# A change to a kernel

A Trainium2 kernel in Tile. Each change is traced through the code before it is run; then its result is given, and at the end why.

## The inputs

From the reference program:

~~~python
D_MODEL = 1024
BATCH = 1
SEQ = 2048
DEPTH = 1
CTX_LEN = 256
GRID_W = 64
W_CONV = D_MODEL
W_LRU = D_MODEL
LRU_BLOCKS = 8
LRU_BW = W_LRU // LRU_BLOCKS
CONV_A_WIDTH = 3
CONV_B_WIDTH = 4
LRU_C = 8.0
RMS_EPS = 1e-6
PROJ_WIDTHS = (W_CONV, W_CONV, W_CONV, W_CONV, W_LRU, W_LRU, D_MODEL, D_MODEL)
SPLIT_POINTS = tuple(int(v) for v in np.cumsum(PROJ_WIDTHS)[:-1])
D_IN = int(sum(PROJ_WIDTHS))
kernel_name = "hybrid_shortconv_rglru_dit_block"
_drawn_inputs = setup_inputs
def setup_inputs(seed: int = 0) -> dict:
    key = jax.random.key(seed)
    ks = jax.random.split(key, 20)
    f32 = jnp.float32
    nrm = lambda k, shape, s: jax.random.normal(k, shape, f32) * s
    x = nrm(ks[0], (BATCH, SEQ, D_MODEL), 1.0)
    c = nrm(ks[1], (BATCH, D_MODEL), 1.0)
    ctx = nrm(ks[2], (BATCH, CTX_LEN, D_MODEL), 1.0)
    c_ctx = nrm(ks[3], (D_MODEL,), 1.0)
    w_ada = nrm(ks[4], (DEPTH, D_MODEL, 3 * D_MODEL), D_MODEL ** -0.5)
    b_ada = nrm(ks[5], (DEPTH, 3 * D_MODEL), 0.02)
    norm_g = 1.0 + nrm(ks[6], (DEPTH, D_MODEL), 0.05)
    w_in = nrm(ks[7], (DEPTH, D_MODEL, D_IN), D_MODEL ** -0.5)
    conv3_w = nrm(ks[8], (DEPTH, CONV_A_WIDTH, W_CONV), CONV_A_WIDTH ** -0.5)
    conv4_w = nrm(ks[9], (DEPTH, CONV_B_WIDTH, W_LRU), CONV_B_WIDTH ** -0.5)
    conv4_b = nrm(ks[10], (DEPTH, W_LRU), 0.02)
    lru_wr = nrm(ks[11], (DEPTH, 2, LRU_BLOCKS, LRU_BW, LRU_BW), LRU_BW ** -0.5)
    lru_br = nrm(ks[12], (DEPTH, 2, W_LRU), 0.02)
    lru_wi = nrm(ks[13], (DEPTH, 2, LRU_BLOCKS, LRU_BW, LRU_BW), LRU_BW ** -0.5)
    lru_bi = nrm(ks[14], (DEPTH, 2, W_LRU), 0.02)
    a_pow = jax.random.uniform(ks[15], (DEPTH, 2, W_LRU), f32, 0.9, 0.999)
    base = a_pow ** (1.0 / LRU_C)
    lru_lambda = jnp.log(base) - jnp.log1p(-base)
    w_out_a = nrm(ks[16], (DEPTH, W_CONV, D_MODEL), W_CONV ** -0.5)
    w_out_b = nrm(ks[17], (DEPTH, W_LRU, D_MODEL), W_LRU ** -0.5)
    w_o = nrm(ks[18], (DEPTH, D_MODEL, D_MODEL), D_MODEL ** -0.5)
    final_g = 1.0 + nrm(ks[19], (D_MODEL,), 0.05)
    return {"x": x, "c": c, "ctx": ctx, "c_ctx": c_ctx, "w_ada": w_ada, "b_ada": b_ada,
            "norm_g": norm_g, "w_in": w_in, "conv3_w": conv3_w, "conv4_w": conv4_w,
            "conv4_b": conv4_b, "lru_wr": lru_wr, "lru_br": lru_br, "lru_wi": lru_wi,
            "lru_bi": lru_bi, "lru_lambda": lru_lambda, "w_out_a": w_out_a,
            "w_out_b": w_out_b, "w_o": w_o, "final_g": final_g}
def setup_inputs(seed=0):
    import zlib
    import numpy as np
    out = dict(_drawn_inputs(seed))
    spreads = {}
    factors = {'ctx': 10.762, 'lru_br': 26.868, 'lru_bi': 8.0}
    for name, (base, spread) in spreads.items():
        noise = np.random.default_rng([zlib.crc32(name.encode()), seed]).standard_normal(out[name].shape)
        drawn = base * np.exp(spread * noise) if base else spread * noise
        out[name] = __import__('jax').numpy.asarray(drawn.astype(out[name].dtype))
    for name, factor in factors.items():
        out[name] = (out[name] * factor).astype(out[name].dtype)
    return out
~~~

## The kernel

This version passes the check below.

~~~python
from contextlib import ExitStack
import concourse.bass as bass
import concourse.tile as tile
from concourse import mybir
from concourse._compat import with_exitstack
F32 = mybir.dt.float32
F32R = mybir.dt.float32r
AF = mybir.ActivationFunctionType
ALU = mybir.AluOpType
PSUM = bass.MemoryType.PSUM
P = 128
D = 1024
K = D // P
SEQ = 2048
CTX = 256
T = 512
NT = SEQ // T
ROW = 64
EPS = 1e-6
PARAMS = (("g", K), ("bada", 3 * K), ("w3", 3 * K), ("w4", 4 * K), ("b4", K), ("br", 2 * K),
          ("bi", 2 * K), ("lam", 2 * K), ("fg", K), ("c", K), ("cc", K))
NPAR = sum(n for _, n in PARAMS)
@with_exitstack
def trunk(ctx: ExitStack, tc: tile.TileContext, par, eye2, xT, ctxT, wada, wgate, crow, win, woa, wob, wo, lru, out):
    nc = tc.nc
    act, dve, pe = nc.scalar, nc.vector, nc.tensor
    A = act.activation
    def load(dst, src):
        nc.sync.dma_start(out=dst, in_=src)
    def stt(o, a, s, b, op0, op1, **kw):
        dve.scalar_tensor_tensor(o, a, s, b, op0=op0, op1=op1, **kw)
    M, AD, SU = ALU.mult, ALU.add, ALU.subtract
    ps = ctx.enter_context(tc.tile_pool(name="ps", bufs=6, space=PSUM))
    bd = ctx.enter_context(tc.tile_pool(name="bd", bufs=2, space=PSUM))
    cst = ctx.enter_context(tc.tile_pool(name="cst", bufs=1))
    big = ctx.enter_context(tc.tile_pool(name="big", bufs=4))
    wp = ctx.enter_context(tc.tile_pool(name="wp", bufs=2))
    def acc(name):
        return ps.tile([P, T], F32, tag="acc", name=name)
    h_dram = tc.dram_tile([2, P, K, T], F32, name="h_dram")
    pk_dram = tc.dram_tile([K, 2, P, 3, T], F32, name="pk_dram")
    yl_dram = tc.dram_tile([K, NT, P, T], F32, name="yl_dram")
    pa_dram = tc.dram_tile([K, NT, P, T], F32, name="pa_dram")
    ctx.enter_context(tc.manual_schedule())
    pr = cst.tile([P, NPAR], F32, name="pr")
    load(pr, par)
    eye = cst.tile([2, 2], F32, name="eye")
    load(eye, eye2)
    pv, o = {}, 0
    for nme, n in PARAMS:
        pv[nme] = pr[:, o:o + n]
        o += n
    def col(nme, j):
        return pv[nme][:, j:j + 1]
    ones = cst.tile([P, P], F32, name="ones")
    dve.memset(ones, 1.0)
    epsd = cst.tile([P, 1], F32, name="epsd")
    dve.memset(epsd, EPS)
    sc = cst.tile([P, K, 2], F32, name="sc")
    A(sc[:, :, 0], pv["c"], AF.Sigmoid)
    A(sc[:, :, 1], pv["cc"], AF.Sigmoid)
    dve.tensor_mul(sc[:, :, 0], sc[:, :, 0], pv["c"])
    dve.tensor_mul(sc[:, :, 1], sc[:, :, 1], pv["cc"])
    ns = cst.tile([P, 2 * K], F32, name="ns")
    hs = cst.tile([P, 2 * K], F32, name="hs")
    st = cst.tile([P, K, 2], F32, name="st")
    ab = cst.tile([P, 2, 2, K], F32, name="ab")
    gate = cst.tile([P, K], F32, name="gate")
    order = []
    for hf in range(2):
        for c in range(K):
            order += [win[4 * K + c], win[2 * K + c], win[c], win[K + c], win[3 * K + c]]
        order += [win[6 * K + d] for d in range(K)]
        order += [woa[d] for d in range(K)]
    for hf in range(2):
        order += [win[5 * K + c] for c in range(K)]
        order += [win[7 * K + d] for d in range(K)]
        order += [wob[d] for d in range(K)]
        order += [wo[d] for d in range(K)]
    raws, parts, special = {}, {}, {}
    def fetch(i):
        if i < len(order) and i not in raws:
            raws[i] = wp.tile([P, K, P], F32, tag="wr", name=f"wr{i}")
            load(raws[i], order[i])
    def split(i):
        if i >= len(order):
            return
        fetch(i)
        if i in special:
            hi, lo = special[i]()
        else:
            hi = wp.tile([P, K, P], F32R, tag="wh", name=f"wh{i}")
            lo = wp.tile([P, K, P], F32R, tag="wl", name=f"wl{i}")
        A(hi, raws[i], AF.Copy)
        dve.tensor_sub(lo, raws[i], hi)
        parts[i] = (hi, lo)
        fetch(i + 1)
    def gemm(dst, w, x, passes=(0, 1, 2), ks=range(K)):
        (wh, wl), (xh, xl) = w, x
        for j in passes:
            a, b = ((wh, xh), (wl, xh), (wh, xl))[j]
            for k in ks:
                pe.matmul(dst, a[:, k, :], b[:, k, :], start=j == 0 and k == 0, stop=j == 2 and k == K - 1)
    def unit(i, t, x, mid=None):
        a = acc(f"a{i}_{t}")
        if mid:
            gemm(a, parts[i], x[t], (0,))
            mid()
            gemm(a, parts[i], x[t], (1, 2))
        else:
            gemm(a, parts[i], x[t])
        return a
    def rsq(dst, ss, tmp):
        A(dst, ss, AF.Ln, bias=epsd, scale=1.0 / D)
        A(dst, dst, AF.Exp, scale=-0.5)
        stt(tmp, dst, -0.5 / D, dst, M, M)
        stt(tmp, ss, D * EPS, tmp, AD, M)
        stt(dst, tmp, 1.5, dst, AD, M)
    def bcast_sum(src):
        a = acc("ss")
        n = src.shape[-1]
        pe.matmul(a[:, :n], ones, src, start=True, stop=True)
        return a[:, :n]
    def pq(tag, name, dt=F32R):
        return big.tile([P, K, T], dt, tag=tag, name=name)
    def pair(tag, name):
        return [(pq(tag, f"{name}{t}h"), pq(tag, f"{name}{t}l")) for t in range(2)]
    lag = []
    def flush():
        while lag:
            lag.pop(0)()
    def put(dst, k, x):
        hi, lo = dst[0][:, k, :], dst[1][:, k, :]
        A(hi, x, AF.Copy)
        lag.append(lambda: dve.tensor_sub(lo, x, hi))
    def put_h(dst, k, x):
        hi, lo = dst[0][:, k, :], dst[1][:, k, :]
        b = ab[:, 0, 1, k:k + 1]
        A(hi, x, AF.Identity, bias=b)
        lag.append(lambda: stt(lo, x, b, hi, AD, SU))
    def mod(x, rs, k, v=0):
        stt(x, x, ab[:, v, 0, k:k + 1], rs, M, M)
    hT = pair("P", "hA")
    cxs = ExitStack()
    cx = cxs.enter_context(tc.tile_pool(name="cx", bufs=1))
    hc = cx.tile([P, K, CTX], F32, name="hc")
    xs = [pq("Q", f"xs{t}", F32) for t in range(2)]
    qt = pq("Q", "qt", F32)
    rss = [qt[:, 0, :], qt[:, 1, :], qt[:, 2, :CTX]]
    w23 = []
    def square(x, n, key, j):
        sq = qt[:, key:K:K - 1 - key, :n] if j == 0 else qt[:, 3 + 2 * (j % 2):5 + 2 * (j % 2), :n]
        A(sq, x[:, 2 * j:2 * j + 2, :], AF.Square)
        return sq
    def sums(x, n, key):
        s2 = square(x, n, key, 0)
        for j in range(1, K // 2):
            dve.tensor_add(s2, s2, square(x, n, key, j))
        dve.tensor_add(rss[key], rss[key], qt[:, K - 1, :n])
    def newton(key, n, b):
        tmp_, r = qt[:, K - 1, :n], rss[key]
        stt(tmp_, r, -0.5 / D, r, M, M)
        stt(tmp_, b, D * EPS, tmp_, AD, M)
        stt(r, tmp_, 1.5, r, AD, M)
    def hmod(t, *ks):
        for k in ks:
            mod(xs[t][:, k, :], rss[t], k)
    def hput(t, *ks):
        for k in ks:
            put_h(hT[t], k, xs[t][:, k, :])
    def los(n):
        for _ in range(n):
            lag.pop(0)()
    def rln(key, b):
        A(rss[key], b, AF.Ln, bias=epsd, scale=1.0 / D)
        A(rss[key], rss[key], AF.Exp, scale=-0.5)
    def hcmod(k):
        mod(hc[:, k, :], rss[2], k, 1)
        A(hc[:, k, :], hc[:, k, :], AF.Identity, bias=ab[:, 1, 1, k:k + 1])
    def wdest(j):
        def f():
            if not w23:
                w23.append(pq("Q", "w23"))
            return [w23[0][:, :, (2 * j + h) * P:(2 * j + h + 1) * P] for h in range(2)]
        return f
    def wdest4():
        w = pq("Q", "w4x")
        return w[:, :, 0:P], w[:, :, P:2 * P]
    special[2], special[3], special[4] = wdest(0), wdest(1), wdest4
    with tc.tile_pool(name="s0", bufs=1) as s0:
        wcs = {}
        def xload(t):
            for j in range(2):
                k = slice(j * K // 2, (j + 1) * K // 2)
                load(xs[t][:, k, :], xT[t, :, k, :])
        def wload(m, mid=None):
            wcs[m] = s0.tile([P, K, 4 * P], F32, tag="wc", name=f"wc{m}", bufs=2)
            for j in range(2):
                k = slice(j * K // 2, (j + 1) * K // 2)
                load(wcs[m][:, k, :], wada[m, :, k, :])
                if mid and j == 0:
                    xload(0)
        wload(0)
        wload(1, "x0")
        lam = pv["lam"]
        t0 = s0.tile([P, 2 * K], F32, name="t0")
        t1 = s0.tile([P, 2 * K], F32, name="t1")
        q = s0.tile([P, 2 * K], F32, name="q")
        stt(t0, lam, -1.0, lam, M, ALU.max)
        A(t0, t0, AF.Exp, scale=-1.0)
        dve.tensor_scalar(q, t0, 2.0, None, op0=AD)
        dve.reciprocal(q, q)
        dve.tensor_mul(q, q, t0)
        dve.tensor_mul(t0, q, q)
        dve.memset(t1, 1.0 / 19)
        for j in range(17, 0, -2):
            dve.tensor_mul(t1, t1, t0)
            dve.tensor_scalar(t1, t1, 1.0 / j, None, op0=AD)
        dve.tensor_mul(t1, t1, q)
        dve.tensor_scalar(q, lam, -1.0, 0.0, op0=M, op1=ALU.max)
        stt(t1, t1, 2.0, q, M, AD)
        dve.tensor_scalar(ns, t1, -8.0, None, op0=M)
        dve.tensor_scalar(hs, t1, 4.0, None, op0=M)
        rows = {}
        def matvec(m, ks=range(K)):
            if 0 in ks:
                rows[m] = acc(f"row{m}")[:2, :]
            for k in ks:
                pe.matmul(rows[m], sc[:, k, :], wcs[m][:, k, :], start=k == 0, stop=k == K - 1)
        def evac(m):
            r = rows[m]
            rows[m] = s0.tile([2, 4 * P], F32, tag="rows", name=f"rows{m}", bufs=2)
            A(rows[m], r, AF.Copy)
        def turn(m):
            mv = bd.tile([P, T], F32, tag="bd", name="mods")[:, :8].rearrange("p (a j v) -> p a j v", a=2, j=2)
            for a in range(2):
                for j in range(2):
                    q_ = (2 * a + j) * P
                    pe.matmul(mv[:, a, j, :], rows[m][:, q_:q_ + P], eye, start=True, stop=True)
            k = 2 * m
            for v in range(2):
                s_, b_ = ab[:, v, 0, k:k + 2], ab[:, v, 1, k:k + 2]
                dve.tensor_add(s_, mv[:, 0, :, v], pv["bada"][:, K + k:K + k + 2])
                dve.tensor_add(b_, mv[:, 1, :, v], pv["bada"][:, k:k + 2])
                stt(s_, s_, 1.0, pv["g"][:, k:k + 2], AD, M)
        matvec(0)
        wload(2)
        evac(0)
        sums(xs[0], T, 0)
        matvec(1, range(4))
        turn(0)
        matvec(1, range(4, 6))
        b0 = bcast_sum(rss[0])
        rln(0, b0)
        matvec(1, range(6, K))
        wload(3)
        fetch(0)
        fetch(1)
        load(hc, ctxT)
        xload(1)
        evac(1)
        newton(0, T, b0)
        matvec(2, range(5))
        turn(1)
        matvec(2, range(5, K))
        hmod(0, 0, 1)
        hput(0, 0, 1)
        hmod(0, 2, 3)
        evac(2)
        hput(0, 2, 3)
        los(4)
        matvec(3, range(4))
        turn(2)
        matvec(3, range(4, K))
        hmod(0, 4, 5)
        split(0)
        hput(0, 4, 5)
        los(2)
        split(1)
        evac(3)
        sums(hc, CTX, 2)
        aL, aG = acc("aL"), acc("aG")
        k6, k8 = range(6), range(6, K)
        def lg(p_, ks):
            for i, a in enumerate((aL, aG)):
                gemm(a, parts[i], hT[0], (p_,), ks)
        lg(0, k6)
        turn(3)
        hmod(0, 6, 7)
        hput(0, 6, 7)
        los(2)
    lg(1, k6)
    b2 = bcast_sum(rss[2])
    lg(0, k8)
    lg(1, k8)
    lg(2, range(K))
    for half in range(2):
        base = half * 7 * K
        ya = []
        with tc.tile_pool(name=f"lp{half}", bufs=1) as lp:
            def lt(tag, bufs=1, shape=(P, T), dt=F32):
                return lp.tile(list(shape), dt, tag=tag, name=tag, bufs=bufs)
            def scan(o, a, u, init):
                dve.tensor_tensor_scan(o, a, u, init, op0=M, op1=AD)
            wrs = {}
            def bd_fetch(c):
                if c < K:
                    wrs[c] = lt("br", 1, (P, 4, P))
                    load(wrs[c], lru[c])
            bd_fetch(0)
            def step(c):
                S = {}
                i0 = base + 5 * c
                def bd_split():
                    S["bw"] = lt("bh", 1, (P, 4, P), F32R), lt("bl", 1, (P, 4, P), F32R)
                    A(S["bw"][0], wrs[c], AF.Copy)
                    dve.tensor_sub(S["bw"][1], wrs[c], S["bw"][0])
                    bd_fetch(c + 1)
                def conv4(a, xc, r):
                    A(xc, a, AF.Identity, scale=col("w4", 2 * K + c), bias=col("b4", c))
                    av = a.rearrange("p (g r) -> p g r", r=r)
                    xv = xc.rearrange("p (g r) -> p g r", r=r)
                    stt(xv[:, :, 2:], av[:, :, :r - 2], col("w4", c), xv[:, :, 2:], M, AD)
                    stt(xv[:, :, 1:], av[:, :, :r - 1], col("w4", K + c), xv[:, :, 1:], M, AD)
                    stt(xv[:, :, :r - 1], av[:, :, 1:], col("w4", 3 * K + c), xv[:, :, :r - 1], M, AD)
                def split_x(xc):
                    n = xc.shape[-1]
                    xh, xl = lt("xh", 1, dt=F32R)[:, :n], lt("xl", 1, dt=F32R)[:, :n]
                    A(xh, xc, AF.Copy)
                    dve.tensor_sub(xl, xc, xh)
                    S["x"] = (xh, xl)
                def alloc_gates(t, n=T):
                    pk = lt("pk", 2, (P, 3, T))
                    S[t, 0] = [lt(x)[:, :n] for x in ("rf", "if", "af")]
                    S[t, 1] = [lt("rb")[:, :n], pk[:, 1, :n], pk[:, 0, :n]]
                    S[t] = pk
                def bdmm(t, d, n=T):
                    (bh, bl), (xh, xl) = S["bw"], S["x"]
                    S["g"] = g = []
                    p_ = bd.tile([P, T], F32, tag="bd", name="bdp") if n < T else None
                    for j in range(2):
                        if n < T:
                            q_ = p_[:, j * n:(j + 1) * n]
                        else:
                            q_ = bd.tile([P, T], F32, tag="bd", name="bdp")
                        for m, (w, v) in enumerate(((bh, xh), (bl, xh), (bh, xl))):
                            pe.matmul(q_, w[:, 2 * d + j, :], v, start=m == 0, stop=m == 2)
                        g.append(q_)
                def sig(t, d):
                    for q_, dst, b in zip(S["g"], S[t, d], ("br", "bi")):
                        A(dst, q_, AF.Sigmoid, bias=col(b, d * K + c))
                def decay(t):
                    for d in range(2):
                        r, i, a = S[t, d]
                        A(a, r, AF.Exp, scale=ns[:, d * K + c:d * K + c + 1])
                        A(r, r, AF.Tanh, scale=hs[:, d * K + c:d * K + c + 1])
                    for d in range(2):
                        A(S[t, d][0], S[t, d][0], AF.Sqrt)
                def drive(t, xc, d):
                    r, i, a = S[t, d]
                    dve.tensor_mul(i, i, xc)
                    stt(r, a, 1.0, r, AD, M)
                    dve.tensor_mul(i, i, r)
                def cx_gemm(w=None):
                    a = acc("ac")[:, :CTX]
                    for k in range(K):
                        pe.matmul(a, (raws[i0] if w is None else w)[:, k, :], hc[:, k, :], start=k == 0, stop=k == K - 1)
                    S["xcc"] = lt("xc", 2)[:, :CTX]
                    conv4(a, S["xcc"], CTX)
                    split_x(S["xcc"])
                def cx_bd():
                    alloc_gates("c", CTX)
                    for d in range(2):
                        bdmm("c", d, CTX)
                        sig("c", d)
                def cx_scan():
                    decay("c")
                    pk = S["c"]
                    drive("c", S["xcc"], 0)
                    r, i, a = S["c", 0]
                    scan(pk[:, 2, :CTX], a, i, 0.0)
                    dve.tensor_copy(st[:, c, 0:1], pk[:, 2, CTX - 1:CTX])
                    drive("c", S["xcc"], 1)
                    r, i, a = S["c", 1]
                    scan(i[:, ::-1], a[:, ::-1], i[:, ::-1], 0.0)
                    dve.tensor_copy(st[:, c, 1:2], i[:, 0:1])
                def conv_x(t, a):
                    S["xc", t] = lt("xc", 2)
                    conv4(a, S["xc", t], ROW)
                def gc(t, a):
                    S["gc", t] = lt("gc", 2)
                    A(S["gc", t], a, AF.Copy)
                def scans(t):
                    pk = S[t]
                    drive(t, S["xc", t], 0)
                    r, i, a = S[t, 0]
                    init = st[:, c, 0:1] if t == 0 else S[0][:, 2, T - 1:T]
                    scan(pk[:, 2, :], a, i, init)
                    drive(t, S["xc", t], 1)
                    if half == 0:
                        load(pk_dram[c, t], pk)
                    if t == 1:
                        dve.tensor_copy(st[:, c, 0:1], pk[:, 2, T - 1:T])
                        if half == 1:
                            for tt in (1, 0):
                                pk = S[tt]
                                init = st[:, c, 1:2] if tt else S[1][:, 1, 0:1]
                                scan(pk[:, 1, ::-1], pk[:, 0, ::-1], pk[:, 1, ::-1], init)
                                dve.tensor_add(pk[:, 2, :], pk[:, 2, :], pk[:, 1, :])
                                load(yl_dram[c, 2 + tt], pk[:, 2, :])
                            dve.tensor_copy(st[:, c, 1:2], S[0][:, 1, 0:1])
                def conv3(t, a):
                    cv = S["gc", t]
                    dve.tensor_mul(cv, a, cv)
                    y = S["y", t] = lt("cn", 2)
                    dve.tensor_scalar(y, cv, col("w3", K + c), None, op0=M)
                    cv_, yv = (z.rearrange("p (g r) -> p g r", r=ROW) for z in (cv, y))
                    stt(yv[:, :, 1:], cv_[:, :, :ROW - 1], col("w3", c), yv[:, :, 1:], M, AD)
                    stt(yv[:, :, :ROW - 1], cv_[:, :, 1:], col("w3", 2 * K + c), yv[:, :, :ROW - 1], M, AD)
                def gb(t, a):
                    dve.tensor_mul(S["y", t], S["y", t], a)
                def za(t, a):
                    sg = lt("sg", 2)
                    A(sg, a, AF.Sigmoid)
                    dve.tensor_mul(sg, sg, a)
                    dve.tensor_mul(S["y", t], S["y", t], sg)
                    flush()
                    if not ya:
                        ya.extend(pair("Q", f"ya{half}"))
                    put(ya[t], c, S["y", t])
                if half == 0 and c == 0:
                    split(2)
                    w0 = lt("pk", 2, (P, 3, T))[:, :2, :].rearrange("p a (b n) -> p (a b) n", n=P)
                    load(w0, order[0])
                    sums(xs[1], T, 1)
                    split(3)
                    load(h_dram[0], xs[0])
                    conv_x(0, aL)
                    bs = []
                    aV = unit(2, 0, hT, lambda: bs.append(bcast_sum(rss[1])))
                    b1 = bs[0]
                    A(rss[2], b2, AF.Ln, bias=epsd, scale=1.0 / D)
                    A(rss[1], b1, AF.Ln, bias=epsd, scale=1.0 / D)
                    A(rss[1], rss[1], AF.Exp, scale=-0.5)
                    A(rss[2], rss[2], AF.Exp, scale=-0.5)
                    newton(1, T, b1)
                    newton(2, CTX, b2)
                    gc(0, aG)
                    hmod(1, 0, 1)
                    hput(1, 0, 1)
                    for k in range(K):
                        hcmod(k)
                    split(4)
                    aB = unit(3, 0, hT)
                    cx_gemm(w0)
                    hmod(1, 2, 3, 4, 5, 6, 7)
                    hput(1, 2, 3, 4, 5, 6, 7)
                    bd_split()
                    aZ = unit(4, 0, hT)
                    cx_bd()
                    flush()
                    split_x(S["xc", 0])
                    load(h_dram[1], xs[1])
                    a = unit(0, 1, hT)
                    alloc_gates(0)
                    bdmm(0, 0)
                    cx_scan()
                    sig(0, 0)
                    conv3(0, aV)
                    gb(0, aB)
                    split(5)
                    conv_x(1, a)
                    a = unit(1, 1, hT)
                    bdmm(0, 1)
                    sig(0, 1)
                    split_x(S["xc", 1])
                    decay(0)
                    gc(1, a)
                    split(6)
                    za(0, aZ)
                    scans(0)
                    a = unit(2, 1, hT)
                    alloc_gates(1)
                    bdmm(1, 0)
                    sig(1, 0)
                    conv3(1, a)
                    a = unit(3, 1, hT)
                    bdmm(1, 1)
                    sig(1, 1)
                    decay(1)
                    gb(1, a)
                    a = unit(4, 1, hT)
                    scans(1)
                    za(1, a)
                    return
                if half == 0:
                    cx_gemm()
                a = unit(i0, 0, hT)
                bd_split()
                if half == 0:
                    cx_bd()
                conv_x(0, a)
                if half == 0:
                    cx_scan()
                split_x(S["xc", 0])
                flush()
                a = unit(i0, 1, hT)
                split(i0 + 2)
                conv_x(1, a)
                a = unit(i0 + 1, 0, hT)
                gc(0, a)
                alloc_gates(0)
                bdmm(0, 0)
                sig(0, 0)
                a = unit(i0 + 1, 1, hT)
                bdmm(0, 1)
                split(i0 + 3)
                gc(1, a)
                sig(0, 1)
                split_x(S["xc", 1])
                decay(0)
                a = unit(i0 + 2, 0, hT)
                conv3(0, a)
                scans(0)
                a = unit(i0 + 2, 1, hT)
                alloc_gates(1)
                bdmm(1, 0)
                split(i0 + 4)
                sig(1, 0)
                conv3(1, a)
                a = unit(i0 + 3, 0, hT)
                bdmm(1, 1)
                sig(1, 1)
                decay(1)
                gb(0, a)
                a = unit(i0 + 3, 1, hT)
                split(i0 + 5)
                gb(1, a)
                scans(1)
                a = unit(i0 + 4, 0, hT)
                za(0, a)
                a = unit(i0 + 4, 1, hT)
                split(i0 + 6)
                za(1, a)
            for c in range(K):
                step(c)
            flush()
        if half == 0:
            cxs.close()
        with tc.tile_pool(name=f"op{half}", bufs=1) as op:
            sgs, rst, xps = {}, {}, {}
            def xfetch(n):
                if half == 0 and n < 16:
                    xps[n] = op.tile([P, 2, T], F32, tag="xp", name=f"xp{n}", bufs=3)
                    load(xps[n], xT[2 + n % 8 // 4, :, 2 * (n % 4):2 * (n % 4) + 2, :])
            xfetch(0)
            xfetch(1)
            i0 = base + 5 * K
            for n in range(2 * K):
                d, t = n // 2, n % 2
                a = unit(i0 + d, t, hT)
                if t:
                    split(i0 + d + 2)
                s = sgs[d, t] = op.tile([P, T], F32, tag="sm", name="sm", bufs=16)
                A(s, a, AF.Sigmoid)
                if half == 0 and n < 8:
                    tt, x = 2 + n // 4, xps.pop(n)
                    if n % 4 == 0:
                        rst[tt] = op.tile([P, T], F32, tag=f"ss{tt}", name=f"ss{tt}")
                    for j in range(2):
                        if n % 4 == 0 and j == 0:
                            A(rst[tt], x[:, 0, :], AF.Square)
                        else:
                            A(x[:, j, :], x[:, j, :], AF.Square)
                            dve.tensor_add(rst[tt], rst[tt], x[:, j, :])
                    xfetch(n + 2)
                if half == 0 and n in (8, 10):
                    tt = 2 + (n - 8) // 2
                    rsq(rst[tt], bcast_sum(rst[tt]), op.tile([P, T], F32, tag="tm", name="tm2"))
            if half == 0:
                hN = pair("P", "hB")
            i0 = base + 6 * K
            for n in range(2 * K):
                d, t = n // 2, n % 2
                a = unit(i0 + d, t, ya)
                if t:
                    split(i0 + d + 2)
                s = sgs[d, t]
                dve.tensor_mul(s, s, a)
                load(pa_dram[d, 2 * half + t], s)
                if half == 0 and n < 8:
                    x, tt = xps.pop(8 + n), n // 4
                    for j in range(2):
                        k = 2 * (n % 4) + j
                        mod(x[:, j, :], rst[2 + tt], k)
                        put_h(hN[tt], k, x[:, j, :])
                    flush()
                    xfetch(n + 10)
        if half == 0:
            hT = hN
    bp = ctx.enter_context(tc.tile_pool(name="bp", bufs=1))
    tail = []
    def w4(name):
        return bp.tile([P, 2, T], F32, tag="w4", name=name, bufs=8)
    def tmp(name):
        return bp.tile([P, T], F32, tag="tp", name=name, bufs=7)
    LAST = ((1, 0, T), (0, 0, T // 2), (0, T // 2, T // 2))
    lds, ldq = [], []
    for half in (1, 0):
        h2 = slice(2 * half, 2 * half + 2)
        lds += [yl_dram[d, h2].rearrange("t p n -> p t n") for d in range(K)]
        lds += [pa_dram[d, h2].rearrange("t p n -> p t n") for d in range(K)]
        if half == 1:
            lds += [xT[h2, :, d, :].rearrange("t p n -> p t n") for d in range(K)]
        else:
            lds += [xT[t, :, 2 * j:2 * j + 2, n:n + m] for t, n, m in LAST for j in range(4)]
    def ld_fetch():
        if lds:
            src = lds.pop(0)
            x = bp.tile([P, 2, T], F32, tag="ld", name="ld", bufs=2)[:, :, :src.shape[-1]]
            load(x, src)
            ldq.append(x)
    def ld():
        x = ldq.pop(0)
        ld_fetch()
        return x
    def norm_out(zt, ss, n, dsts):
        rsq(ss, bcast_sum(ss), tmp("tm3")[:, :n])
        out_jobs = []
        for d in range(K):
            def job(d=d):
                z = zt(d)
                stt(z, z, col("fg", d), ss, M, M)
                if dsts(d):
                    load(*dsts(d))
            out_jobs.append(job)
        return out_jobs
    for half in (1, 0):
        base = 14 * K + (1 - half) * 4 * K
        yb = pair("Q" if half else "P", f"yb{half}")
        if half == 1:
            ld_fetch()
            cb = w4("cb")
            cv = cb.rearrange("p t n -> p (t n)")
            sb = w4("sb")
            sv = sb.rearrange("p t n -> p (t n)")
            load(cv, crow.broadcast_to([P, D]))
            A(sv, cv, AF.Sigmoid)
            dve.tensor_mul(cv, cv, sv)
        for c in range(K):
            if half == 1:
                wg = w4("wg").rearrange("p t n -> p (t n)")
                load(wg, wgate[c])
            yl = ld()
            for t in range(2):
                a = unit(base + c, t, hT)
                if t:
                    split(base + c + 2)
                flush()
                s = tmp("sz")
                A(s, a, AF.Sigmoid)
                dve.tensor_mul(s, s, a)
                dve.tensor_mul(s, s, yl[:, t, :])
                put(yb[t], c, s)
                if half == 1 and t == 0:
                    stt(wg, wg, 1.0, cv, M, M, accum_out=gate[:, c:c + 1])
                if tail:
                    tail.pop(0)()
        flush()
        while tail:
            tail.pop(0)()
        if half == 1:
            dve.tensor_add(gate, gate, pv["bada"][:, 2 * K:])
        sgs, pks = {}, {}
        def pk_fetch(n):
            if half == 1 and n < 2 * K:
                pks[n] = [tmp("pk") for _ in range(3)]
                for j in range(3):
                    load(pks[n][j], pk_dram[n // 2, 1 - n % 2, :, j, :])
        pk_fetch(0)
        i0 = base + K
        for n in range(2 * K):
            d, t = n // 2, n % 2
            if t == 0:
                sgs[d] = w4("smb")
            a = unit(i0 + d, t, hT)
            if t:
                split(i0 + d + 2)
            A(sgs[d][:, t, :], a, AF.Sigmoid)
            if half == 1:
                pk_fetch(n + 1)
                ab_, ub, hf = pks.pop(n)
                dve.tensor_tensor_scan(ub[:, ::-1], ab_[:, ::-1], ub[:, ::-1], st[:, d, 1:2], op0=M, op1=AD)
                dve.tensor_copy(st[:, d, 1:2], ub[:, 0:1])
                dve.tensor_add(hf, hf, ub)
                load(yl_dram[d, 1 - t], hf)
        mg = pair("P" if half else "Q", f"mg{half}")
        i0 = base + 2 * K
        for d in range(K):
            pa = ld()
            for t in range(2):
                a = unit(i0 + d, t, yb)
                if t:
                    split(i0 + d + 2)
                flush()
                s = tmp("mgt")
                dve.tensor_mul(s, sgs[d][:, t, :], a)
                dve.tensor_add(s, s, pa[:, t, :])
                put(mg[t], d, s)
        flush()
        i0 = base + 3 * K
        zs = {}
        if half == 1:
            hT = pair("Q", "hC")
            hxs = {}
            def hx_fetch(n):
                if n < 2 * K:
                    hxs[n] = tmp("hx")
                    load(hxs[n], h_dram[n // K, :, n % K, :])
            ssq = [tmp(f"ssq{t}") for t in range(2)]
            hx_fetch(0)
            hx_fetch(1)
            for d in range(K):
                xt = ld()
                z = zs[d] = w4("z")
                for t in range(2):
                    n = 2 * d + t
                    a = unit(i0 + d, t, mg)
                    if t:
                        split(i0 + d + 2)
                    stt(z[:, t, :], a, gate[:, d:d + 1], xt[:, t, :], M, AD)
                    flush()
                    hx = hxs.pop(n)
                    put_h(hT[n // K], n % K, hx)
                    hx_fetch(n + 2)
                    if d == 0:
                        A(ssq[t], z[:, t, :], AF.Square)
                    else:
                        s = tmp("sqt")
                        A(s, z[:, t, :], AF.Square)
                        dve.tensor_add(ssq[t], ssq[t], s)
            flush()
            def start(t, zs=zs, ssq=ssq):
                tail.extend(norm_out(
                    lambda d: zs[d][:, t, :], ssq[t], T,
                    lambda d: (out[d, :, (2 + t) * T:(3 + t) * T], zs[d][:, t, :])))
            tail.append(lambda: (start(0), start(1)))
        else:
            for j in range(K):
                def dest(j=j):
                    if "w" not in zs:
                        zs["w"] = [pq("P", f"wo{n}") for n in range(4)]
                    q_ = slice((j % 4) * P, (j % 4 + 1) * P)
                    return [zs["w"][2 * h + j // 4][:, :, q_] for h in range(2)]
                if j >= 2:
                    special[i0 + j] = dest
            for t, n0, n in LAST:
                ss = tmp("ss")[:, :n]
                sl = slice(n0, n0 + n)
                for d in range(K):
                    if d % 2 == 0:
                        xt = ld()
                        if n0 == 0:
                            zs[t, d // 2] = w4("z")
                    z = zs[t, d // 2][:, d % 2, sl]
                    a = acc("ao")[:, :n]
                    gemm(a, parts[i0 + d], [v[:, :, sl] for v in mg[t]])
                    if t:
                        split(i0 + d + 2)
                    stt(z, a, gate[:, d:d + 1], xt[:, d % 2, :], M, AD)
                    if d == 0:
                        A(ss, z, AF.Square)
                    else:
                        s = tmp("sqt")[:, :n]
                        A(s, z, AF.Square)
                        dve.tensor_add(ss, ss, s)
                    if tail:
                        tail.pop(0)()
                def begin(t=t, n0=n0, n=n, ss=ss, sl=sl):
                    tail.extend(norm_out(
                        lambda d: zs[t, d // 2][:, d % 2, sl], ss, n,
                        lambda d: d % 2 and (
                            out[d - 1:d + 1, :, t * T + n0:t * T + n0 + n].rearrange("d p n -> p d n"),
                            zs[t, d // 2][:, :, sl])))
                tail.append(begin)
            while tail:
                tail.pop(0)()
def kernel(**inputs):
    import numpy as _np
    import concourse.bacc as _bacc
    import concourse.tile as _tile
    from concourse import mybir as _mybir
    from concourse.bass_utils import run_bass_kernel_spmd as _run
    g = {k: _np.asarray(v) for k, v in inputs.items()}
    def cols(v):
        return v.reshape(-1, P).T
    def blocks(w):
        return w.reshape(K, P, -1, P).transpose(2, 1, 0, 3)
    par = _np.concatenate([cols(v) for v in (
        g["norm_g"], g["b_ada"], g["conv3_w"], g["conv4_w"], g["conv4_b"], g["lru_br"], g["lru_bi"],
        g["lru_lambda"], g["final_g"], g["c"], g["c_ctx"])], axis=1)
    wa = g["w_ada"][0]
    ss = wa[:, :2 * D].reshape(K, P, 2, 4, 2 * P)[:, :, ::-1].transpose(3, 1, 0, 2, 4).reshape(4, P, K, 4 * P)
    lw = _np.stack([g["lru_wr"][0], g["lru_wi"][0]], axis=1)
    feed = {
        "par": par,
        "eye2": _np.eye(2, dtype=_np.float32),
        "xT": g["x"][0].reshape(NT, T, K, P).transpose(0, 3, 2, 1),
        "ctxT": g["ctx"][0].reshape(CTX, K, P).transpose(2, 1, 0),
        "wada": ss,
        "wgate": wa[:, 2 * D:].T.reshape(K, P, D),
        "crow": g["c"].reshape(1, D),
        "win": blocks(g["w_in"][0]),
        "woa": blocks(g["w_out_a"][0]),
        "wob": blocks(g["w_out_b"][0]),
        "wo": blocks(g["w_o"][0]),
        "lru": lw.transpose(2, 3, 0, 1, 4).reshape(K, P, 4, P),
    }
    feed = {k: _np.ascontiguousarray(v) for k, v in feed.items()}
    nc = _bacc.Bacc("TRN2", target_bir_lowering=False, num_devices=1)
    args = [nc.dram_tensor(k, v.shape, _mybir.dt.from_np(v.dtype), kind="ExternalInput").ap()
            for k, v in feed.items()]
    o = nc.dram_tensor("outT", (K, P, SEQ), F32, kind="ExternalOutput").ap()
    with _tile.TileContext(nc) as tc:
        trunk(tc, *args, o)
    r = _run(nc, [feed], core_ids=[0])
    y = r.results[0]["outT"]
    return _np.ascontiguousarray(y.reshape(D, SEQ).T).reshape(1, SEQ, D)
~~~

## The check

Each version is built for the chip and then run in the instruction-level simulator with its race detector on. The run must end, and the outputs must be finite and agree with the reference within bounds. A version can fail by a data race, a semaphore race, a deadlock, NaN or inf, wrong values, a read of memory that it has not written, or a refusal by the build. The simulator fills memory that was never written with NaN and refuses most reads of bytes that still belong to an earlier tile. Tile gives a tile its slot at its first write; tiles of one tag take their slots in the order in which the code first writes them, while other ready work may be reordered; a deadlock over slots is found when the kernel is built. The race detector takes semaphore waits and drains, with what follows from them, as order. Queue order serves between TensorE's matmuls and transposes, except in the row-tile case below; on another engine it does not order a compute instruction's write after an earlier compute instruction's read, whatever the distance. It also counts as data races, when nothing orders them, two engines on one PSUM bank and 32-partition quadrant, reads included; two matmuls from different row tiles of one tiling mode into one bank and quadrant; and two Pool instructions in which different Q7 cores both read or both write the same 16 partitions, the cores being counted from each operand's start partition. A wait on an engine's compute instruction covers its earlier compute instructions. Most reads of SBUF or PSUM bytes last written under another tensor's name are refused, padding included.

## Change 1, to the kernel above

~~~diff
--- before.py
+++ after.py
@@ -331,8 +331,10 @@
                     S["x"] = (xh, xl)
                 def alloc_gates(t, n=T):
                     pk = lt("pk", 2, (P, 3, T))
-                    S[t, 0] = [lt(x)[:, :n] for x in ("rf", "if", "af")]
-                    S[t, 1] = [lt("rb")[:, :n], pk[:, 1, :n], pk[:, 0, :n]]
+                    r = [lt(x) for x in ("rf", "if", "af", "rb")] if n == T or c else \
+                        [lt(x, 2) for x in ("sg", "sg", "cn", "cn")]
+                    S[t, 0] = [x[:, :n] for x in r[:3]]
+                    S[t, 1] = [r[3][:, :n], pk[:, 1, :n], pk[:, 0, :n]]
                     S[t] = pk
                 def bdmm(t, d, n=T):
                     (bh, bl), (xh, xl) = S["bw"], S["x"]
@@ -374,7 +376,6 @@
                         bdmm("c", d, CTX)
                         sig("c", d)
                 def cx_scan():
-                    decay("c")
                     pk = S["c"]
                     drive("c", S["xcc"], 0)
                     r, i, a = S["c", 0]
@@ -419,15 +420,20 @@
                     stt(yv[:, :, :ROW - 1], cv_[:, :, 1:], col("w3", 2 * K + c), yv[:, :, :ROW - 1], M, AD)
                 def gb(t, a):
                     dve.tensor_mul(S["y", t], S["y", t], a)
-                def za(t, a):
-                    sg = lt("sg", 2)
+                def zs(t, a):
+                    sg = S["sg", t] = lt("sg", 2)
                     A(sg, a, AF.Sigmoid)
+                def zp(t, a):
+                    sg = S["sg", t]
                     dve.tensor_mul(sg, sg, a)
                     dve.tensor_mul(S["y", t], S["y", t], sg)
                     flush()
                     if not ya:
                         ya.extend(pair("Q", f"ya{half}"))
                     put(ya[t], c, S["y", t])
+                def za(t, a):
+                    zs(t, a)
+                    zp(t, a)
                 if half == 0 and c == 0:
                     split(2)
                     w0 = lt("pk", 2, (P, 3, T))[:, :2, :].rearrange("p a (b n) -> p (a b) n", n=P)
@@ -436,6 +442,7 @@
                     split(3)
                     load(h_dram[0], xs[0])
                     conv_x(0, aL)
+                    bd_split()
                     bs = []
                     aV = unit(2, 0, hT, lambda: bs.append(bcast_sum(rss[1])))
                     b1 = bs[0]
@@ -455,7 +462,6 @@
                     cx_gemm(w0)
                     hmod(1, 2, 3, 4, 5, 6, 7)
                     hput(1, 2, 3, 4, 5, 6, 7)
-                    bd_split()
                     aZ = unit(4, 0, hT)
                     cx_bd()
                     flush()
@@ -464,31 +470,33 @@
                     a = unit(0, 1, hT)
                     alloc_gates(0)
                     bdmm(0, 0)
+                    decay("c")
+                    conv_x(1, a)
+                    sig(0, 0)
+                    split(5)
                     cx_scan()
-                    sig(0, 0)
                     conv3(0, aV)
                     gb(0, aB)
-                    split(5)
-                    conv_x(1, a)
                     a = unit(1, 1, hT)
                     bdmm(0, 1)
                     sig(0, 1)
                     split_x(S["xc", 1])
+                    split(6)
                     decay(0)
                     gc(1, a)
-                    split(6)
-                    za(0, aZ)
-                    scans(0)
                     a = unit(2, 1, hT)
                     alloc_gates(1)
                     bdmm(1, 0)
                     sig(1, 0)
+                    scans(0)
                     conv3(1, a)
                     a = unit(3, 1, hT)
                     bdmm(1, 1)
                     sig(1, 1)
+                    zs(0, aZ)
                     decay(1)
                     gb(1, a)
+                    zp(0, aZ)
                     a = unit(4, 1, hT)
                     scans(1)
                     za(1, a)
@@ -501,6 +509,7 @@
                     cx_bd()
                 conv_x(0, a)
                 if half == 0:
+                    decay("c")
                     cx_scan()
                 split_x(S["xc", 0])
                 flush()
~~~

### Trace

1. Hunks in order.
- `alloc_gates`: for the context at c = 0 the four gate tiles come from tags `sg` (two) and `cn` (two), otherwise from `rf`, `if`, `af`, `rb`.
- `cx_scan` loses `decay("c")`; the generic step calls it just before `cx_scan()`.
- `za` becomes `zs` (sigmoid into `sg`) plus `zp` (products, flush, put).
- In the c = 0 branch, `bd_split()` moves up to before `aV`.
- After `bdmm(0, 0)` the order is now `decay("c")`, `conv_x(1, a)`, `sig(0, 0)`, `split(5)`, `cx_scan()`, `conv3(0, aV)`, `gb(0, aB)`. Tags: `xc`, `rf`, `if`.
- `split(6)` moves before `decay(0)`; `scans(0)` moves after `sig(1, 0)`; `zs(0, aZ)` and `zp(0, aZ)` move after `sig(1, 1)`, so `aZ` lives longer in PSUM.

2. Tags `sg` and `cn`, two slots each. Context tiles: r0 = sg#1, i0 = sg#2, a0 = cn#1, r1 = cn#2. Writers before readers: `sig("c", 0)` writes sg#1 and sg#2, `sig("c", 1)` writes cn#2 and `pk[:, 1]`, `decay("c")` writes cn#1 and `pk[:, 0]`. All precede `cx_scan`. The shapes are sliced `[:, :n]` with n = 256 of 512, and each reader uses the same slice. The next `cn` writer is `conv3(0, aV)`, written after `cx_scan()`; the next `sg` writer is `zs(0, aZ)`, later still. Those slots are free in time.

3. Early `bd_split()`: `wrs[0]` was loaded by `bd_fetch(0)`; `bh` and `bl` have no earlier tile at c = 0. Its `bd_fetch(1)` overwrites `br` only after both split reads. Closed by `wrs[c] = lt("br", 1, ...)` coming after the `tensor_sub`.

4. PSUM. Could `aZ`, now held until `zp(0, aZ)`, exhaust the six `acc` slots? At `unit(0, 1)` the live ones are aV, aB, aZ and the new a: four. After `gb(0, aB)` only aZ and one or two units remain, and `zp(0, aZ)` precedes `unit(4, 1)`. It fits. The `bd` tag has two slots: `bdmm(0, 0)` fills both, `sig(0, 0)` empties them, and `bdmm(0, 1)` follows. Closed.

5. Tag `pk`, two slots: w0 is #1, the context #2, t = 0 #3 and t = 1 #4. #3 is first written by `sig(0, 1)`, after w0 was consumed by `cx_gemm(w0)`. #4 is first written by `sig(1, 1)`, after `cx_scan` finished #2. `scans(1)` still reads `S[0][:, 2, T - 1:T]` from the live #3. No shortage.

6. Tags `rf` and `if`, one slot each. `sig(1, 0)` writes the second `rf` while `scans(0)`, which reads the first through `drive(0, ...)`, is now written after it. Is this a cycle? The writer is ScalarE and the remaining reader is VectorE. `drive(0, ...)` needs `decay(0)` and `S["xc", 0]`, both issued before `sig(1, 0)`, and no VectorE instruction ahead of `scans(0)` needs `sig(1, 0)`. So ScalarE stalls until VectorE has finished the drives, then proceeds. The wait can be satisfied, at a cost in time only.

7. Tag `xc`, declared `lt("xc", 2)`: two slots. Writes in code order at c = 0:
- `conv_x(0, aL)` → xc#1, read last by `scans(0)` through `drive(0, S["xc", 0], ...)`.
- `cx_gemm(w0)` → xc#2 (`S["xcc"]`), read last by `drive("c", S["xcc"], 1)` inside `cx_scan()`.
- `conv_x(1, a)` → xc#3.
Before the change `conv_x(1, a)` came after `cx_scan()`, so xc#2 was free. Now it comes before it, and both slots are still owed reads.

8. Does step 6's escape apply to xc#3? `conv4` first runs `A(xc, a, AF.Identity, ...)` on ScalarE, then three `stt(xv...)` on VectorE that read and update the same tile. In written order on VectorE, those three `stt` stand ahead of `cx_scan()`'s `drive("c", S["xcc"], 0)` and `drive("c", S["xcc"], 1)`.

The chain is: the `stt` on xc#3 wait for A(xc#3); A(xc#3) waits for a slot; the earliest slot is xc#2, released after `drive("c", S["xcc"], 1)`; that drive sits on VectorE behind the `stt`. xc#1 is no help, since its last read is in `scans(0)`, still later on the same queue. The circle closes. The Trainium skill's TensorE page calls the VectorE queue strict FIFO, so nothing is overtaken at run time.

9. Could the drives be placed ahead of the `stt` when the kernel is built? Their inputs are ready: `decay("c")` and `sig("c", ...)` come before `conv_x(1, a)` on ScalarE. A scheduler free to reorder could pass the blocked `stt` and issue `cx_scan` first. The kernel, however, enters `tc.manual_schedule()`, whose name says that written order stands within an engine; its body is not printed. Step 6's wait needs only one engine to wait for another, so it does not show reordering inside one engine. If order is kept, ScalarE also stops at A(xc#3), so `sig(0, 0)` and everything behind it stop too.

10. Remaining places. `split(5)` and `split(6)`: weights 2, 3 and 4 use the special Q tiles, so `wh`/`wl` hold only indices 0 and 1 until then. `split(5)` follows `unit(0, 1)`, which frees index 0; `split(6)` follows `unit(1, 1)`, which frees index 1. `st[:, c, 0:1]` is still written by `cx_scan` before `scans(0)`. `xh`/`xl`: `split_x(S["xc", 1])` follows `bdmm(0, 1)`. `ya` in Q: `zp(0, aZ)` comes later than the old `za(0, aZ)`, so slots are freer. For c > 0, `decay("c")` still precedes `cx_scan()`. The local `zs` function belongs to `step` and does not meet the later `zs = {}`. Nothing else fails.

11. Weighing. Data order and values hold everywhere, since the framework's dependencies cover each moved read. The one fault is the third `xc` tile, whose VectorE work is written ahead of the reads that would free its slot. With order kept per engine it is certain, and it is met while building. The doubt is whether the builder may lift `cx_scan` over the blocked `stt`. The forecast is a slot deadlock.

Verdict before the run: it deadlocks (chance of passing: 17 in 100).

### Result

The version deadlocked.

~~~text
DeadlockException: Deadlock detected!
Tile wr7_694 (needed by I-695, InstDMACopy from kernel.py::29) is waiting for a slot of tag 'wr' of pool 'wp' (bufs=2); all of that tag's slots are held by wr5_460, wr6_633.
Tile xc_622 (needed by I-623, InstActivation from kernel.py::320) is waiting for a slot of tag 'xc' (without tag= or offset=, a tile's tag is its name) of pool 'lp0' (bufs=2); all of that tag's slots are held by xc_387, xc_496.
Tile bdp_676 (needed by I-677, InstMatmult from kernel.py::349) is waiting for a slot of tag 'bd' of pool 'bd' (bufs=2); all of that tag's slots are held by bdp_608, bdp_612.
If the tiles on a line above must be live at the same time, raise bufs= for their tag or give some of them another tag.
  line 833, in kernel: with _tile.TileContext(nc) as tc:
~~~

## Trying a fix

Steps 7 and 8 found it: `xc_622` is `conv_x(1, a)`; `xc_387` and `xc_496` hold both slots for `scans(0)` and `cx_scan()`. `bdp_676` and `wr7_694` wait behind it. Moving `S["xcc"]` to `gc`, where a slot is free, keeps the new order.

~~~diff
--- before.py
+++ after.py
@@ -368,5 +368,5 @@
                     for k in range(K):
                         pe.matmul(a, (raws[i0] if w is None else w)[:, k, :], hc[:, k, :], start=k == 0, stop=k == K - 1)
-                    S["xcc"] = lt("xc", 2)[:, :CTX]
+                    S["xcc"] = lt("xc" if w is None else "gc", 2)[:, :CTX]
                     conv4(a, S["xcc"], CTX)
                     split_x(S["xcc"])
~~~

At c = 0 only two `xc` tiles remain live, so `conv_x(1, a)` has a slot. In `gc`, `gc(0, aG)` and the context hold two; `gc(1, a)` comes after `cx_scan()` and `conv3(0, aV)` released both. Shapes and buffer counts stay, so no space is added. The remaining risk is the later `sig(1, 0)` before `scans(0)`, a wait of ScalarE on VectorE whose inputs are already issued. No second cycle is visible. Chance of passing: 88 in 100.

The patched version passed the check.

The run confirms that the cycle is gone and that the new order fits its slots; the patched version was not run on a chip. The patch cures the fault for the check and keeps every move of the change. It gives up the spare `gc` slot: `gc(1, a)` may now have to wait until `cx_scan()` or `conv3(0, aV)` releases one. No run tested the change's hunks one by one.

## Why change 1 failed

The deciding rule, from the message and the code: a third tile of a two-slot tag cannot wait on reads queued behind its own consumers. Before the change, `cx_scan()` stood ahead of `conv_x(1, a)`, so `drive("c", S["xcc"], 1)` had released a slot of `xc` before the three `stt` of that `conv4` came up on VectorE.

On a chip. The build stops while the instructions are being ordered, so no program exists and nothing reaches a chip.

The trace in hindsight. Steps 7 and 8 decided it: the slot count on `xc`, then the circle through the VectorE queue.

Step 9 rested on the unprinted body of `tc.manual_schedule()`. The result settles its doubt: `cx_scan()` was not lifted over the blocked `stt`. Its remark that `sig(0, 0)` stops too agrees with the `bdp_676` line. The wait on `rf` in step 6 is still in the patched version, which passed. That step is incomplete where it ends the wait with the drives: `if` is also read by the forward `scan` in `scans(0)`, so the write to the next `if` tile in `sig(1, 0)` waits for that scan too.

To carry over. When a first write to a tile is moved earlier, or a last read of another tile of its tag is moved later, list the tiles then holding that tag. If they fill its slots, check that at least one of them has no remaining use queued behind work that needs the new tile.
